# A change to a kernel

A Trainium2 kernel in raw Bass. Each change is traced through the code before it is run; then its result is given, and at the end why.

## The inputs

From the reference program:

~~~python
D_MODEL = 1024
BATCH = 1
SEQ = 256
DEPTH = 2
N_EVEN = (DEPTH + 1) // 2
N_ODD = DEPTH // 2
EPS = 1e-6
GRID_W = 64
MEM_LEN = 256
MEM_HEADS = 4
MEM_HEAD_DIM = 64
MEM_WIDTH = MEM_HEADS * MEM_HEAD_DIM
NA_HEADS = 12
NA_HEAD_DIM = 64
NA_WIDTH = NA_HEADS * NA_HEAD_DIM
NA_WIN_ROWS = 8
NA_WIN_COLS = 16
NA_QBLOCK = 16
NA_BAND = 32
GLA_HEADS = 4
GLA_DK = 96
GLA_DV = 192
GLA_KW = GLA_HEADS * GLA_DK
GLA_VW = GLA_HEADS * GLA_DV
GLA_GATE_RANK = 16
GLA_GATE_NORM = 16.0
GLA_CHUNK = 64
D_FF = 2816
N_EXPERTS = 8
TOP_K = 2
D_FF_EXPERT = 3584
MOE_BLOCK = 256
MIX_WIDTH = NA_WIDTH + MEM_WIDTH
EVEN_IN = 3 * NA_WIDTH + MEM_WIDTH
ODD_IN = 2 * GLA_KW + 2 * GLA_VW + 2 * GLA_GATE_RANK + MEM_WIDTH
kernel_name = "hybrid_natten_gla_moe_encoder"
_drawn_inputs = setup_inputs
def setup_inputs(seed: int = 0) -> dict:
    key = jax.random.key(seed)
    ks = iter(jax.random.split(key, 32))
    D = D_MODEL
    def nrm(shape, scale):
        return scale * jax.random.normal(next(ks), shape, jnp.float32)
    def gain(shape):
        return 1.0 + nrm(shape, 0.02)
    return {
        "x": nrm((BATCH, SEQ, D), 1.0),
        "mem": nrm((BATCH, MEM_LEN, D), 1.0),
        "even_norm1": gain((N_EVEN, D)),
        "even_w_in": nrm((N_EVEN, D, EVEN_IN), D ** -0.5),
        "even_rpb": nrm((N_EVEN, NA_HEADS, 2 * NA_WIN_ROWS - 1, 2 * NA_WIN_COLS - 1), 0.2),
        "even_w_out": nrm((N_EVEN, MIX_WIDTH, D), MIX_WIDTH ** -0.5),
        "even_norm2": gain((N_EVEN, D)),
        "even_w_gate": nrm((N_EVEN, D, D_FF), D ** -0.5),
        "even_w_up": nrm((N_EVEN, D, D_FF), D ** -0.5),
        "even_w_down": nrm((N_EVEN, D_FF, D), D_FF ** -0.5),
        "odd_norm1": gain((N_ODD, D)),
        "odd_w_in": nrm((N_ODD, D, ODD_IN), D ** -0.5),
        "odd_w_gk_fwd": nrm((N_ODD, GLA_GATE_RANK, GLA_KW), GLA_GATE_RANK ** -0.5),
        "odd_b_gk_fwd": nrm((N_ODD, GLA_KW), 0.1),
        "odd_w_gk_bwd": nrm((N_ODD, GLA_GATE_RANK, GLA_KW), GLA_GATE_RANK ** -0.5),
        "odd_b_gk_bwd": nrm((N_ODD, GLA_KW), 0.1),
        "odd_g_norm": gain((N_ODD, GLA_DV)),
        "odd_w_out": nrm((N_ODD, MIX_WIDTH, D), MIX_WIDTH ** -0.5),
        "odd_norm2": gain((N_ODD, D)),
        "odd_w_router": nrm((N_ODD, D, N_EXPERTS), D ** -0.5),
        "odd_w_gate": nrm((N_ODD, N_EXPERTS, D, D_FF_EXPERT), D ** -0.5),
        "odd_w_up": nrm((N_ODD, N_EXPERTS, D, D_FF_EXPERT), D ** -0.5),
        "odd_w_down": nrm((N_ODD, N_EXPERTS, D_FF_EXPERT, D), D_FF_EXPERT ** -0.5),
        "mem_norm": gain((D,)),
        "w_mem_kv": nrm((D, 2 * MEM_WIDTH), D ** -0.5),
        "final_norm": gain((D,)),
    }
def setup_inputs(seed=0):
    import zlib
    import numpy as np
    out = dict(_drawn_inputs(seed))
    spreads = {}
    factors = {'even_norm1': 2.964,
     'odd_b_gk_fwd': 17.678,
     'mem_norm': 8.0,
     'final_norm': 21.973,
     'even_norm2': 5.982,
     'odd_w_gk_fwd': 7.024,
     'odd_w_gk_bwd': 8.0,
     'odd_b_gk_bwd': 8.0,
     'odd_g_norm': 59.508,
     'odd_norm2': 8.0,
     'odd_norm1': 2.762}
    for name, (base, spread) in spreads.items():
        noise = np.random.default_rng([zlib.crc32(name.encode()), seed]).standard_normal(out[name].shape)
        drawn = base * np.exp(spread * noise) if base else spread * noise
        out[name] = __import__('jax').numpy.asarray(drawn.astype(out[name].dtype))
    for name, factor in factors.items():
        out[name] = (out[name] * factor).astype(out[name].dtype)
    return out
~~~

## The kernel

This version passes the check below. Parts that the changes do not touch are left out, as marked.

~~~python
from contextlib import ExitStack
import concourse.bass as bass
from concourse import mybir
ALU = mybir.AluOpType
ACT = mybir.ActivationFunctionType
F32 = mybir.dt.float32
F32R = mybir.dt.float32r
I32 = mybir.dt.int32
U32 = mybir.dt.uint32
AX_X = mybir.AxisListType.X
P = 128
D = 1024
T = 256
TT = T // P
KD = D // P
EPS = 1e-6
HEAD = 64
NA_HEADS, MEM_HEADS = 12, 4
GRID_W = 64
# ... lines 20 to 25 left out
KW, VW = GH * DK, GH * DV
# ... lines 27 to 30 left out
E = 8
# ... lines 32 to 34 left out
CUT = 3
# ... lines 36 to 38 left out
FC = 512
NC = FE // FC
UNIT_SLOTS = 6 * NC
# ... lines 42 to 51 left out
S_OUT0 = S_IN0 + N_IN0
S_FF = S_OUT0 + N_OUT
S_IN1 = S_FF + N_FF
S_OUT1 = S_IN1 + N_IN1
S_MOE = S_OUT1 + N_OUT
# ... lines 57 to 63 left out
BY_HALF = [(t, n) for n in range(2) for t in range(TT)]
BIAS_A, BIAS_B, BIAS_GROUPS = 4, 6, -(-GRID_W // 7)
# ... lines 66 to 82 left out
def ff_slot(kind, c):
    if kind == "down":
        return S_FF + (3 * (c + 1) + 1 if c + 1 < FF_N else 3 * FF_N - 1)
    return S_FF + (0 if c == 0 else 3 * c - 1) + (1 if kind == "up" else 0)
# ... lines 87 to 124 left out
def build(nc, col, tables, shifts, x, mem, gains, rpb, gate_aug, g_norm, router, mem_kv, even_in, even_out,
          even_gate, even_up, even_down, odd_in, odd_out, exp_gate, exp_up, exp_down, out):
    with ExitStack() as ctx:
        def sb(name, shape, dt=F32):
            return ctx.enter_context(nc.sbuf_tensor(name, shape, dt))
        def sem(name):
            return ctx.enter_context(nc.semaphore(name))
        ps = ctx.enter_context(nc.psum_tensor("ps", [P, 8, 512], F32))
# ... lines 133 to 136 left out
        xn = sb("xn", [P, TT, D])
# ... lines 138 to 141 left out
        gain = sb("gain", [P, D])
# ... lines 143 to 147 left out
        rstd = sb("rstd", [P, 6 * TT])
        gain_of = sb("gain_of", [P, 5 * KD])
# ... lines 150 to 155 left out
        slots = nc.dram_tensor("slots", (UCOLS * P, 2), F32, kind="Internal").ap()
        slots_by_unit = slots.rearrange("(u p) w -> p u w", p=P)
# ... lines 158 to 165 stand in the diff
        states = sb("states", [P, 2, 3, DV])
        ARENA = 13464
        rt_sb = states[:].rearrange("p d k n -> p (d k n)")[:, 0:KD * E].rearrange("p (k e) -> p k e", k=KD)
        with nc.sbuf_tensor("memT", [P, 2, KD, T], F32R) as memT:
            memT_hi, memT_lo = memT[:, 0], memT[:, 1]
        arena = sb("arena", [P, ARENA])
        top = [0]
        def take(n):
            a = top[0]
            top[0] += n
            assert top[0] <= ARENA, top[0]
            return arena[:, a:a + n]
# ... lines 178 to 180 left out
        ident, iota = const("ident"), const("iota")
# ... lines 182 to 223 left out
        silu_sb = take(2 * 512).rearrange("p (b n) -> p b n", b=2)
        hid = take(2 * 512).rearrange("p (b n) -> p b n", b=2)
# ... lines 226 to 231 stand in the diff
        gx_hi, gx_lo = xt_hi[:, :, 0:P], xt_lo[:, :, 0:P]
        y_rows = arena[:, r_at + D:r_at + 2 * D]
# ... lines 234 to 242 left out
        def cum_ps(d):
# ... lines 244 to 258 stand in the diff
        r_prods = take(2 * TT * E).rearrange("p (j t e) -> p j t e", j=2, t=TT)
        r_slot = take(2 * TT).rearrange("p (j t) -> p j t", j=2)
        r_m1, r_m2, r_idx, r_gap, r_gap_exp, r_w1 = (take(TT) for _ in range(6))
        r_over, r_number, r_shift = take(E), take(E), take(E)
# ... lines 263 to 269 stand in the diff
            return ps[0:DK, bank, DV * place:DV * (place + 1)]
        landed = [sem(f"landed_{r}") for r in range(RAW)]
        moe_land = [sem(f"moe_land_{q}") for q in range(MOE_SEMS)]
        hi_ready, lo_ready, slot_done = sem("hi_ready"), sem("lo_ready"), sem("slot_done")
        tables_in, rpb_in, mem_in, x_in, gain_in, gains_in, early_in = (
            sem("tables_in"), sem("rpb_in"), sem("mem_in"), sem("x_in"), sem("gain_in"), sem("gains_in"), sem("early_in"))
# ... lines 276 to 284 stand in the diff
        rp_zeroed, rp_parts, bias_mm, bias_ready = sem("rp_zeroed"), sem("rp_parts"), sem("bias_mm"), sem("bias_ready")
        in0_copied_a, in0_copied_v = sem("in0_copied_a"), sem("in0_copied_v")
# ... lines 287 to 292 stand in the diff
        in1_copied_a, in1_copied_v = sem("in1_copied_a"), sem("in1_copied_v")
        gk_zeroed, zT_ready, gate_done, gate_abs, gate_exp, gate_ln, gate_ready = (
            sem("gk_zeroed"), sem("zT_ready"), sem("gate_done"), sem("gate_abs"), sem("gate_exp"),
            sem("gate_ln"), sem("gate_ready"))
        cum_done, blast_ready, decay_ready, exps_done, diff_ready, qk_ready = (
            sem("cum_done"), sem("blast_ready"), sem("decay_ready"),
            sem("exps_done"), sem("diff_ready"), sem("qk_ready"))
        kd_exp, kd_ready, kd_turned, kdt_ready = (
            sem("kd_exp"), sem("kd_ready"), sem("kd_turned"), sem("kdt_ready"))
        state_done, states_ready, at_done, at_ready, o_done, o_squared, o_ms, o_rstd, o_ready = (
# ... lines 303 to 312 stand in the diff
        pick_ready, gathered, gx_hi_ready, gx_lo_ready = (
            sem("pick_ready"), sem("gathered"), sem("gx_hi_ready"), sem("gx_lo_ready"))
        slots_cleared, row_ids_in, slots_ready, slots_kept, slots_in = (
            sem("slots_cleared"), sem("row_ids_in"), sem("slots_ready"), sem("slots_kept"), sem("slots_in"))
        y_half, y_ready, slot_known, h_kept, pool_turn2 = (
            sem("y_half"), sem("y_ready"), sem("slot_known"), sem("h_kept"), sem("pool_turn2"))
        pool_turn, rows_kept, rows_known, rows_in = (
# ... lines 320 to 324 left out
        def _(sp):
# ... lines 326 to 404 left out
            sp.wait_ge(units_ready, 1)
            n_more = sp.value_load(unit_i[0:1, 0:1], min_val=0, max_val=3)
            for i in range(MAX_UNITS - E):
                with sp.If(n_more > i):
# ... lines 409 to 421 stand in the diff
        def _(act):
            cut = [0]
            def high_to(last):
                while cut[0] <= last:
                    n = cut[0]
                    w = slot_width(n)
                    if n < S_MOE:
                        act.wait_ge(landed[n % RAW], 16 * (n // RAW + 1))
                    else:
                        act.wait_ge(moe_land[n - S_MOE], 16)
                    if n >= CUT:
                        act.wait_ge(slot_done, n - CUT + 1)
                    act.activation(w_hi[:, n % CUT, 0:w], raw[:, n % RAW, 0:w], ACT.Copy).then_inc(hi_ready, 1)
                    cut[0] += 1
# ... lines 436 to 438 left out
            def mean_squares(i, src, pieces):
                for t, n in pieces:
                    cols = slice(512 * n, 512 * (n + 1))
                    act.activation(xn[:, t, cols], src[:, t, cols], ACT.Square, scale=float(D) ** -0.5,
                                   accum_out=ss[:, TT * i + t, n:n + 1]).then_inc(sumsq_ready, 1)
            def turned_high(i):
                for b in range(4):
# ... lines 446 to 452 stand in the diff
                for t in tokens:
                    k = TT * i + t
                    act.wait_ge(rstd_ready, k + 1)
                    for n in range(2):
                        cols = slice(512 * n, 512 * (n + 1))
                        act.activation(xn[:, t, cols], src[:, t, cols], ACT.Copy,
                                       scale=rstd[:, k:k + 1]).then_inc(xn_ready[t], 1)
# ... lines 460 to 526 left out
            step(S_OUT0 + 1, mixed=5, turned=6, scored=7)
            mixed_high(6)
# ... lines 529 to 546 stand in the diff
            for c in range(FF_N):
                high_to(ff_slot("gate", c) - 1 + CUT)
                act.wait_ge(slot_done, ff_slot("gate", c) + 1)
                if c >= 2:
# ... lines 551 to 557 stand in the diff
                    act.wait_ge(ff_lo, c - 1)
# ... lines 559 to 645 left out
            for i in range(GH):
# ... lines 647 to 649 left out
                for t in range(TT):
# ... lines 651 to 653 left out
                    act.activation(junk[:, k % 2, :], o_ps(i, t), ACT.Square,
# ... lines 655 to 661 stand in the diff
            def gather_high(v, b):
                act.wait_ge(gathered, v * 2 + (b + 1))
                act.activation(gx_hi[:, 4 * b:4 * b + 4, :],
# ... lines 665 to 671 stand in the diff
                done = [CUT]
# ... lines 673 to 717 left out
        def _(pool):
# ... lines 719 to 739 left out
            for i in range(GH):
                pool.wait_ge(o_squared, TT * (i + 1))
                k = slice(TT * i, TT * (i + 1))
                pool.tensor_scalar(gss[:, 1, k], gss[:, 0, k], 1.0 / DV, EPS, ALU.mult, ALU.add).then_inc(o_ms, 1)
# ... lines 744 to 762 stand in the diff
            pool.wait_ge(slots_ready, 2)
# ... lines 764 to 786 left out
        def _(dve):
            cut = [0]
            own = [0]
            def mark(ins):
                ins.then_inc(dve_own, 1)
                own[0] += 1
            def settle():
                dve.wait_ge(dve_own, own[0])
            def low_to(last):
                while cut[0] <= last:
                    n = cut[0]
                    w = slot_width(n)
                    dve.wait_ge(hi_ready, n + 1)
                    dve.tensor_tensor(w_lo[:, n % CUT, 0:w], raw[:, n % RAW, 0:w],
                                      w_hi[:, n % CUT, 0:w].bitcast(F32), ALU.subtract).then_inc(lo_ready, 1)
                    cut[0] += 1
# ... lines 803 to 805 left out
            def add_eps(i, pieces, tokens=range(TT)):
                for t in tokens:
                    k = TT * i + t
                    dve.wait_ge(sumsq_ready, 4 * i + pieces.index((t, 1)) + 1)
                    dve.tensor_scalar(ss[:, k, 0:1], ss[:, k, 0:1], ss[:, k, 1:2], EPS, ALU.add,
                                      ALU.add).then_inc(eps_added, 1)
            def norm(i, src, tokens):
                for t in tokens:
                    k = TT * i + t
                    dve.wait_ge(rstd_ready, k + 1)
                    for n in range(2):
                        cols = slice(512 * n, 512 * (n + 1))
# ... lines 818 to 824 stand in the diff
                    dve.wait_ge(rstd_ready, k + 1)
                    dve.scalar_tensor_tensor(xn[:, t, cols], src[:, t, cols], rstd[:, k:k + 1], gain[:, cols],
                                             ALU.mult, ALU.mult).then_inc(xn_ready[t], 1)
            def turned_low(i):
                for b in range(4):
# ... lines 830 to 836 stand in the diff
            def scores_shifted(m):
# ... lines 838 to 852 left out
            def probs_scaled(m):
                for a in range(2):
# ... lines 855 to 858 left out
                    for t in range(TT):
                        dve.tensor_scalar(s_a[:, a, t, :], s_a[:, a, t, :], stat[:, n, t, 2:3], None,
                                          ALU.mult).then_inc(probs_ready, 1)
            def mixed_low(m):
                dve.wait_ge(mix_hi, m + 1)
# ... lines 864 to 879 stand in the diff
                    dve.wait_ge(bias_mm, g + 1)
# ... lines 881 to 942 left out
            step(S_IN0 + 4, mixed=0)
# ... lines 944 to 952 stand in the diff
            step(S_IN0 + 9, copies=4, mixed=3, scored=5)
            step(S_OUT0, mixed=4, scored=6)
# ... lines 955 to 959 left out
            for c in range(2):
                for t in range(TT):
                    if t == 0:
                        dve.wait_ge(out_bank, c + 1)
                    else:
# ... lines 965 to 973 stand in the diff
            for c in range(FF_N):
# ... lines 975 to 980 stand in the diff
                dve.wait_ge(ff_sum, 2 * c + 2)
                dve.wait_ge(ff_silu, c + 1)
                dve.tensor_tensor(hid[:, c % 2, :], silu_sb[:, c % 2, :], hid[:, c % 2, :],
                                  ALU.mult).then_inc(ff_hid, 1)
# ... lines 985 to 988 left out
            for q, (t, n) in enumerate(BY_TOKEN):
                if q < 3:
                    dve.wait_ge(ff_bank, q + 1)
# ... lines 992 to 998 stand in the diff
            products(I_Z + 1)
# ... lines 1000 to 1108 left out
            for b in range(3):
                if b == 2:
                    o_norm(GH - 1)
# ... lines 1112 to 1122 stand in the diff
            def over_e(a):
                return a.unsqueeze(2).broadcast_to([P, TT, E])
            def first_of_largest(src, m, cand, idx, onehot):
# ... lines 1126 to 1130 left out
                settle()
                mark(dve.tensor_reduce(idx, cand, AX_X, ALU.min))
# ... lines 1133 to 1149 stand in the diff
            dve.wait_ge(row_ids_in, 16)
            mark(dve.reciprocal(slot_pair[:, 0, :, 1], r_w1))
            settle()
            dve.tensor_tensor(slot_pair[:, 1, :, 1], r_gap_exp, slot_pair[:, 0, :, 1], ALU.mult).then_inc(slots_ready, 1)
            dve.wait_ge(ranks_done, 1)
            dve.wait_ge(masks_ready, 1)
            mark(dve.scalar_tensor_tensor(r_cand, ps[:, 1, 0:TT * E].rearrange("p (t e) -> p t e", t=TT), 1.0,
                                          r_mask, ALU.add, ALU.mult))
            settle()
# ... lines 1159 to 1165 stand in the diff
                                  ps[:, 2 + b, :].rearrange("p (k t) -> p k t", k=4),
                                  gx_hi[:, 4 * b:4 * b + 4, :].bitcast(F32), ALU.subtract
                                  ).then_inc(gx_lo_ready, 1)
            dve.wait_ge(ranks_done, 2)
# ... lines 1170 to 1178 left out
            mark(dve.tensor_copy(unit_f[:, 0:1], r_number[:, E - 1:E]))
            settle()
# ... lines 1181 to 1188 stand in the diff
            settle()
            mark(dve.tensor_scalar(r_shift, r_shift, float(E - 2), float(P), ALU.add, ALU.mult))
# ... lines 1191 to 1199 left out
            dve.tensor_copy(slot_of[:], r_slot).then_inc(slots_ready, 1)
            dve.memset(ss[:, TT * 5:TT * 6, :], 0.0).then_inc(y_ready, 1)
# ... lines 1202 to 1208 stand in the diff
                        dve.wait_ge(hi_ready, u * UNIT_SLOTS + (n + 1))
                        for at, src in moe_raw(done[0]):
                            cols = slice(at, at + src.shape[1])
                            ins = dve.tensor_tensor(w_lo[:, n % CUT, cols], src,
                                                    w_hi[:, n % CUT, cols].bitcast(F32), ALU.subtract)
                        ins.then_inc(lo_ready, 1)
                        done[0] += 1
                def hT_low(i):
# ... lines 1217 to 1223 stand in the diff
                        hT_low(c - 1)
                    if c < NC - 1:
                        low_unit(moe_slot("up", c, 1) + CUT)
                    dve.wait_ge(slot_done, u * UNIT_SLOTS + (S_MOE + moe_slot("up", c, 1) + 1))
# ... lines 1228 to 1242 left out
                gather_low(u + 1, 0)
# ... lines 1244 to 1250 stand in the diff
        def _(pe):
            def mul3(dst, a, b, start, stop, shared=False):
                pe.matmul(dst, a[0], b[0], start=start, stop=False, skip_group_check=shared)
                pe.matmul(dst, a[0], b[1], start=False, stop=False, skip_group_check=shared)
                return pe.matmul(dst, a[1], b[0], start=False, stop=stop, skip_group_check=shared)
# ... lines 1256 to 1258 left out
            def part(pair, *idx):
                return [a[(slice(None),) + idx] for a in pair]
# ... lines 1261 to 1270 stand in the diff
                            ins.then_inc(turned, 1)
            def tokens_of(k, tok):
                return part(xt, k, tok)
# ... lines 1274 to 1280 stand in the diff
                    pe.wait_ge(lo_ready, n + 1)
# ... lines 1282 to 1288 stand in the diff
                            a = part(w, k4, cols)
                            b = left(k, tok)
# ... lines 1291 to 1456 left out
            pe.wait_ge(mix_lo, 8)
# ... lines 1458 to 1469 stand in the diff
                        n = ff_slot(kind, c)
                        w = slot(n, KD)
# ... lines 1472 to 1474 left out
                        for j in range(2):
                            for k in range(KD):
                                if n == S_FF and j == 0 and k % 2 == 0:
                                    pe.wait_ge(xt_lo_ready, 8 + k // 2 + 1)
                                whi, wlo = part(w, k, slice(P * j, P * (j + 1)))
                                dst = ps[:, 2 * (kind == "up") + j, :]
                                pe.matmul(dst, whi, xt_both[:, k], start=(k == 0), stop=False,
# ... lines 1482 to 1493 stand in the diff
                            for j in range(2):
                                ins = mul3(ps[:, 4 + 2 * t + half, :],
# ... lines 1496 to 1610 left out
            def turn_heads(b):
                pe.wait_ge(o_ready, TT * (b + 2))
                for k in (2 * b, 2 * b + 1):
                    for t in range(TT):
                        o = T * (k % 2) + P * t
                        ins = pe.transpose(ps[:, b, o:o + P], o1[:, t, P * k:P * (k + 1)], ident)
                ins.then_inc(o_turned, 1)
# ... lines 1618 to 1622 left out
            for i in range(GH):
# ... lines 1624 to 1637 left out
                for t in range(TT):
# ... lines 1639 to 1641 left out
                    for d in range(2):
                        for half in range(2):
# ... lines 1644 to 1646 left out
                            if 0 <= k <= 2:
                                ins = pe.matmul(ps[CH * half:CH * half + CH, 6 + i % 2, c0:c0 + DV],
                                                qe[0:DK, d, o:o + CH], state_bufs[i % 2][0:DK, d, k, :],
# ... lines 1650 to 1668 stand in the diff
            for dst, second in ((ps[:, 1, E:2 * E], before), (ps[:, 0, 0:E], ones)):
                pe.matmul(dst, ones, r_mask[:, 0, :], start=True, stop=False)
                pe.matmul(dst, second, r_mask[:, 1, :], start=False, stop=True).then_inc(ranks_done, 1)
            def gather(b):
# ... lines 1673 to 1682 stand in the diff
            n_more = pe.value_load(unit_i[0:1, 0:1], min_val=0, max_val=3)
# ... lines 1684 to 1784 left out
~~~

## The check

Each version is built for the chip and then run in the instruction-level simulator with its race detector on. The run must end, and the outputs must be finite and agree with the reference within bounds. A version can fail by a data race, a semaphore race, a deadlock, NaN or inf, wrong values, a read of memory that it has not written, or a refusal by the build. The simulator fills memory that was never written with NaN and refuses most reads of bytes that still belong to an earlier tile.

## Change 1, to the kernel above

~~~diff
--- before.py
+++ after.py
@@ -158,8 +158,7 @@
         row_to = sb("row_to", [P, 1], U32)
         slot_wt = sb("slot_wt", [P, 1])
         h_rows = nc.dram_tensor("h_rows", (T + P, D), F32, kind="Internal").ap()
-        rt_hi = sb("rt_hi", [P, KD, E], F32R)
-        rt_lo = sb("rt_lo", [P, KD, E], F32R)
+        rt_gained = sb("rt_gained", [P, KD, E])
         unit_i = sb("unit_i", [P, 4], I32)
         row_of = sb("row_of", [P, 1], U32)
         xn_rows = nc.dram_tensor("xn_rows", (T + P, D), F32, kind="Internal").ap()
@@ -226,6 +225,7 @@
         pick = take(TT * P).rearrange("p (t s) -> p t s", t=TT)
         u_slot = take(TT * E).rearrange("p (t e) -> p t e", t=TT)
         unit_f = take(4)
+        root_row = arena[:, ARENA - T:ARENA]
         r_at = top[0]
         gx_rows = arena[:, r_at:r_at + D]
         assert r_at + 2 * D <= ARENA - ARENA_PLACES * HALF
@@ -244,15 +244,20 @@
             return ps[0:DK, 6 - 2 * d:8 - 2 * d, :].rearrange("p b (n c) -> p (b n) c", c=CH)
         def mixed(pair, p):
             return pair[0][:, p, :] if p < 4 else pair[1][:, (p - 4) // 2, T * (p % 2):T * (p % 2 + 1)]
+        def turn_ps(i, b):
+            return ps[:, b + 2 if i == 2 else b, :]
         def out0_ps(c, t):
             return ps[:, (0, 1, 6, 7)[2 * c + t], :]
         def o_ps(i, t):
             return ps[:, 6 + i % 2, DV * t:DV * (t + 1)]
+        def turned_ps(bank, tokens):
+            return ps[:, bank, :].rearrange("p (k t) -> p k t", k=2)[:, :, tokens]
         def out_ps(first_bank, c, t):
             return ps[:, 4 + (first_bank + 2 * c + t) % 4, :]
         top[0] = r_at
         def by_expert():
             return take(TT * E).rearrange("p (t e) -> p t e", t=TT)
+        h_turned = arena[:, 0:KD * T].rearrange("p (k t) -> p k t", k=KD)
         r_logit, r_cand, r_rest, r_mask, r_past, r_place = (by_expert() for _ in range(6))
         r_one = take(2 * TT * E).rearrange("p (j t e) -> p j t e", j=2, t=TT)
         r_one1, r_one2 = r_one[:, 0], r_one[:, 1]
@@ -263,7 +268,6 @@
         r_sel = take(3 * E).rearrange("p (j e) -> p j e", j=3)
         r_prod = take(3 * E).rearrange("p (j e) -> p j e", j=3)
         r_sum = take(3)
-        r_logitT = take(T)
         assert top[0] <= ARENA - ARENA_PLACES * HALF
         def STATE_PS(d, k):
             bank, place = ((0, 0), (1, 0), (0, 1))[k] if d == 0 else ((1, 1), (2, 0), (5, 0))[k]
@@ -276,9 +280,8 @@
         gnorm_in, router_in, gate_w_in, stored = (
             sem("gnorm_in"), sem("router_in"), sem("gate_w_in"), sem("stored"))
         half_ready, zT_ones, at_zeroed = sem("half_ready"), sem("zT_ones"), sem("at_zeroed")
-        sumsq_ready, eps_added, rstd_ready, gains_turned, gains_ready, xn_gained = (
-            sem("sumsq_ready"), sem("eps_added"), sem("rstd_ready"), sem("gains_turned"), sem("gains_ready"),
-            sem("xn_gained"))
+        sumsq_ready, eps_added, rstd_ready, gains_turned, gains_ready = (
+            sem("sumsq_ready"), sem("eps_added"), sem("rstd_ready"), sem("gains_turned"), sem("gains_ready"))
         xn_ready = [sem(f"xn_ready_{t}") for t in range(TT)]
         turned, xt_hi_ready, xt_lo_ready = sem("turned"), sem("xt_hi_ready"), sem("xt_lo_ready")
         kv_copied_a, kv_copied_v = sem("kv_copied_a"), sem("kv_copied_v")
@@ -287,6 +290,7 @@
         scores_done, scores_max, probs_exp, probs_ready, probs_turned, probsT_ready, heads_done = (
             sem("scores_done"), sem("scores_max"), sem("probs_exp"), sem("probs_ready"),
             sem("probs_turned"), sem("probsT_ready"), sem("heads_done"))
+        root_spread, root_kept, ff_scaled = sem("root_spread"), sem("root_kept"), sem("ff_scaled")
         mix_hi, mix_lo, out_bank, out_added = sem("mix_hi"), sem("mix_lo"), sem("out_bank"), sem("out_added")
         ff_rest, ff_sum, ff_silu, ff_hid, ff_hi, ff_lo, ff_bank, ff_added = (
             sem("ff_rest"), sem("ff_sum"), sem("ff_silu"), sem("ff_hid"), sem("ff_hi"), sem("ff_lo"), sem("ff_bank"), sem("ff_added"))
@@ -303,10 +307,11 @@
             sem("state_done"), sem("states_ready"), sem("at_done"), sem("at_ready"), sem("o_done"),
             sem("o_squared"), sem("o_ms"), sem("o_rstd"), sem("o_ready"))
         sgn_ready, o_turned = sem("sgn_ready"), sem("o_turned")
-        rt_cut = sem("rt_cut")
+        rt_ready, h_turns, h_copied_a, h_copied_v = (
+            sem("rt_ready"), sem("h_turns"), sem("h_copied_a"), sem("h_copied_v"))
         dve_own = sem("dve_own")
-        logitsT_done, logitsT_copied, logits_done, gap_ready, gap_exp, masks_ready, ranks_done, units_ready = (
-            sem("logitsT_done"), sem("logitsT_copied"), sem("logits_done"), sem("gap_ready"), sem("gap_exp"), sem("masks_ready"),
+        logits_done, gap_ready, gap_exp, masks_ready, ranks_done, units_ready = (
+            sem("logits_done"), sem("gap_ready"), sem("gap_exp"), sem("masks_ready"),
             sem("ranks_done"), sem("units_ready"))
         silu_ready, hid_ready, hid_turned, hT_hi_ready, hT_lo_ready = (
             sem("silu_ready"), sem("hid_ready"), sem("hid_turned"), sem("hT_hi_ready"), sem("hT_lo_ready"))
@@ -409,13 +414,14 @@
                     e = sp.value_load(unit_i[0:1, 1 + i:2 + i], min_val=0, max_val=E - 1)
                     expert_loads((E + i) * UNIT_SLOTS, e)
             expert_loads((n_more + E) * UNIT_SLOTS, 0, count=CUT)
-            sp.wait_ge(xn_gained, 2 * TT)
+            for t in range(TT):
+                sp.wait_ge(xn_ready[t], 8)
             next_gain(5)
             sp.wait_ge(h_kept, (n_more + E) * 16 + 16 * (TT + 1))
             for t in range(TT):
                 sp.dma_start(h[:, t, :], h_rows[P * t:P * (t + 1), :]).then_inc(h_back[t], 16)
             for t in range(TT):
-                sp.wait_ge(xn_ready[t], 12)
+                sp.wait_ge(xn_ready[t], 10)
                 sp.dma_start(out[P * t:P * (t + 1), :], xn[:, t, :]).then_inc(stored, 16)
             sp.wait_ge(stored, 16 * TT)
         @block.scalar
@@ -446,7 +452,7 @@
                     act.wait_ge(turned, 4 * i + b + 1)
                     for k in (2 * b, 2 * b + 1):
                         ins = act.activation((memT_hi if i == 0 else xt_hi)[:, k, :],
-                                             ps[:, b, T * (k % 2):T * (k % 2 + 1)], ACT.Copy,
+                                             turn_ps(i, b)[:, T * (k % 2):T * (k % 2 + 1)], ACT.Copy,
                                              scale=gain_of[:, KD * i + k:KD * i + k + 1])
                     ins.then_inc(xt_hi_ready, 1)
             def norm(i, src, tokens):
@@ -529,18 +535,10 @@
             probs_high(7, 0)
             probs_high(7, 1)
             mixed_high(7)
-            def norm_after_out(i, slot0, added):
-                for c in range(2):
-                    if i == 4:
-                        high_to(slot0 + 2 * c + 1 - c + CUT)
-                    for t in range(TT):
-                        act.wait_ge(out_added, added + 2 * c + t + 1)
-                        mean_squares(i, h, [(t, c)])
-                norm(i, h, range(1))
-                turned_high(i)
-                if i == 2:
-                    high_to(S_FF + 1)
-            norm_after_out(2, S_OUT0, 0)
+            high_to(S_FF + 1)
+            turned_high(2)
+            for q, (t, c) in enumerate(BY_HALF):
+                mean_squares(2, h, [(t, c)])
             def second_part(dst, bank):
                 act.activation(dst.rearrange("p (j t) -> p j t", j=2), ps[:, bank:bank + 2, T:2 * T],
                                ACT.Copy).then_inc(ff_rest, 1)
@@ -551,7 +549,10 @@
                     act.wait_ge(ff_hid, c - 1)
                 second_part(silu_sb[:, c % 2, :], 0)
                 high_to(ff_slot("gate", c) + CUT)
-                act.wait_ge(ff_sum, 2 * c + 1)
+                if c == 0:
+                    act.wait_ge(root_spread, 1)
+                    act.activation(root_row, ps[:, 4, 0:T], ACT.Copy).then_inc(root_kept, 1)
+                act.wait_ge(ff_scaled, c + 1)
                 act.activation(silu_sb[:, c % 2, :], silu_sb[:, c % 2, :], ACT.Silu).then_inc(ff_silu, 1)
                 act.wait_ge(slot_done, ff_slot("up", c) + 1)
                 if c >= 2:
@@ -655,7 +656,22 @@
                                    accum_out=gss[:, 0, k:k + 1]).then_inc(o_squared, 1)
             heads_high(1)
             heads_high(2)
-            norm_after_out(4, S_OUT1, 4)
+            def h_copy(turns, dst, src):
+                act.wait_ge(h_turns, turns)
+                act.activation(dst, src, ACT.Copy).then_inc(h_copied_a, 1)
+            high_to(S_OUT1 + 1 + CUT)
+            for t in range(TT):
+                act.wait_ge(out_added, 4 + t + 1)
+                mean_squares(4, h, [(t, 0)])
+            h_copy(1, h_turned[:, 0:2, :], turned_ps(0, slice(0, T)))
+            high_to(S_OUT1 + 2 + CUT)
+            act.wait_ge(out_added, 4 + 3)
+            mean_squares(4, h, [(0, 1)])
+            for t in range(TT):
+                cols = slice(P * t, P * (t + 1))
+                h_copy(2 + t, h_turned[:, 4:6, cols], turned_ps(2, cols))
+            act.wait_ge(out_added, 4 + 4)
+            mean_squares(4, h, [(1, 1)])
             high_to(S_MOE - 1 + CUT)
             act.wait_ge(gap_ready, 1)
             act.activation(r_gap_exp, r_gap, ACT.Exp).then_inc(gap_exp, 1)
@@ -665,7 +681,11 @@
                                ps[:, 2 + b, :].rearrange("p (k t) -> p k t", k=4),
                                ACT.Copy).then_inc(gx_hi_ready, 1)
             for b in range(2):
-                gather_high(0, b)
+                act.wait_ge(gathered, b + 1)
+                for k in range(4 * b, 4 * b + 4):
+                    ins = act.activation(gx_hi[:, k, :], ps[:, 2 + b, P * (k % 4):P * (k % 4 + 1)], ACT.Copy,
+                                         scale=gain_of[:, 4 * KD + k:4 * KD + k + 1])
+                ins.then_inc(gx_hi_ready, 1)
             act.wait_ge(units_ready, 1)
             n_more = act.value_load(unit_i[0:1, 0:1], min_val=0, max_val=3)
             with act.Fori(0, n_more + E) as u:
@@ -744,19 +764,12 @@
                 pool.wait_ge(o_ms, i + 1)
                 pool.tensor_tensor(gss[:, 2, k], gss[:, 1, k], mhalf[:, 0:TT], ALU.pow).then_inc(o_rstd, 1)
             inverse_root(4)
-            pool.wait_ge(gain_in, 16)
-            pool.wait_ge(turned, 20)
-            for t in range(TT):
-                pool.wait_ge(xn_ready[t], 10)
-                for n in range(2):
-                    cols = slice(512 * n, 512 * (n + 1))
-                    pool.tensor_tensor(xn[:, t, cols], xn[:, t, cols], gain[:, cols], ALU.mult).then_inc(xn_gained, 1)
-            for b in range(TT + 1):
-                pool.wait_ge(xn_gained, 2 * (b % TT + 1))
-                nc.gpsimd.dma_start(xn_rows[P * b:P * (b + 1), :], xn[:, b % TT, :]).then_inc(rows_kept, 16)
             pool.wait_ge(out_added, 8)
             for b in range(TT + 1):
                 nc.gpsimd.dma_start(h_rows[P * b:P * (b + 1), :], h[:, b % TT, :]).then_inc(h_kept, 16)
+            for b in range(TT + 1):
+                pool.wait_ge(xn_ready[b % TT], 8)
+                nc.gpsimd.dma_start(xn_rows[P * b:P * (b + 1), :], xn[:, b % TT, :]).then_inc(rows_kept, 16)
             nc.gpsimd.memset(mhalf[:, 4:5], 0.0).then_inc(pool_turn, 1)
             nc.gpsimd.memset(mhalf[:, 5:6], 0.0).then_inc(pool_turn2, 1)
             pool.wait_ge(slots_cleared, 16)
@@ -818,7 +831,7 @@
                         dve.tensor_scalar(xn[:, t, cols], src[:, t, cols], rstd[:, k:k + 1], None, ALU.mult
                                           ).then_inc(xn_ready[t], 1)
             def norm_gained(i, src):
-                dve.wait_ge(gain_in, 32)
+                dve.wait_ge(gain_in, 16 * (i - 3))
                 for t, n in BY_TOKEN:
                     cols = slice(512 * n, 512 * (n + 1))
                     k = TT * i + t
@@ -830,7 +843,7 @@
                     dve.wait_ge(xt_hi_ready, 4 * i + b + 1)
                     hi, lo = (memT_hi, memT_lo) if i == 0 else (xt_hi, xt_lo)
                     for k in (2 * b, 2 * b + 1):
-                        ins = dve.scalar_tensor_tensor(lo[:, k, :], ps[:, b, T * (k % 2):T * (k % 2 + 1)],
+                        ins = dve.scalar_tensor_tensor(lo[:, k, :], turn_ps(i, b)[:, T * (k % 2):T * (k % 2 + 1)],
                                                        gain_of[:, KD * i + k:KD * i + k + 1], hi[:, k, :].bitcast(F32),
                                                        ALU.mult, ALU.subtract)
                     ins.then_inc(xt_lo_ready, 1)
@@ -864,16 +877,16 @@
                 p = PAIRS0[m]
                 dve.tensor_tensor(mixed((xt_lo, hT_lo), p), ps[:, 5, 0:T], mixed((xt_hi, hT_hi), p).bitcast(F32),
                                   ALU.subtract).then_inc(mix_lo, 1)
-            def add_out(slot0, banks, first_bank):
-                for c in range(2):
-                    low_to(slot0 + 2 * c + CUT)
-                    for t in range(TT):
-                        if t == 0:
-                            dve.wait_ge(out_bank, banks + c + 1)
-                        else:
-                            dve.wait_ge(slot_done, slot0 + 2 * c + 2)
-                        hs = h[:, t, 512 * c:512 * (c + 1)]
-                        dve.tensor_tensor(hs, hs, out_ps(first_bank, c, t), ALU.add).then_inc(out_added, 1)
+            def add_out(c, t):
+                if t == 0:
+                    dve.wait_ge(out_bank, 2 + c + 1)
+                else:
+                    dve.wait_ge(slot_done, S_OUT1 + 2 * c + 2)
+                hs = h[:, t, 512 * c:512 * (c + 1)]
+                dve.tensor_tensor(hs, hs, out_ps(0, c, t), ALU.add).then_inc(out_added, 1)
+            def h_copy(turns, dst, src):
+                dve.wait_ge(h_turns, turns)
+                dve.tensor_copy(dst, src).then_inc(h_copied_v, 1)
             def bias_copy(g0, g1):
                 for g in range(g0, g1):
                     n = min(7, GRID_W - 7 * g)
@@ -944,9 +957,9 @@
             step(S_IN0 + 5, copies=2, mixed=1)
             bias_copy(8, BIAS_GROUPS)
             dve.wait_ge(router_in, 16)
-            dve.tensor_copy(rt_hi[:], rt_sb[:]).then_inc(rt_cut, 1)
-            dve.wait_ge(rt_cut, 1)
-            dve.tensor_tensor(rt_lo[:], rt_sb[:], rt_hi[:].bitcast(F32), ALU.subtract).then_inc(rt_cut, 1)
+            dve.tensor_tensor(rt_gained[:], rt_sb[:], gain_of[:, 4 * KD:5 * KD].unsqueeze(2).broadcast_to([P, KD, E]),
+                              ALU.mult).then_inc(rt_ready, 1)
+            dve.wait_ge(bias_ready, BIAS_GROUPS)
             step(S_IN0 + 6, scored=2)
             step(S_IN0 + 7, copies=3, scored=3)
             step(S_IN0 + 8, mixed=2, scored=4)
@@ -965,9 +978,8 @@
                         dve.wait_ge(slot_done, S_OUT0 + 3 + c)
                     hs = h[:, t, 512 * c:512 * (c + 1)]
                     dve.tensor_tensor(hs, hs, out0_ps(c, t), ALU.add).then_inc(out_added, 1)
+            turned_low(2)
             add_eps(2, BY_HALF)
-            norm(2, h, range(1, TT))
-            turned_low(2)
             def both_parts(dst, bank):
                 d = dst.rearrange("p (j t) -> p j t", j=2)
                 dve.tensor_tensor(d, ps[:, bank:bank + 2, 0:T], d, ALU.add).then_inc(ff_sum, 1)
@@ -975,6 +987,13 @@
                 low_to(ff_slot("gate", c) - 1 + CUT)
                 dve.wait_ge(ff_rest, 2 * c + 1)
                 both_parts(silu_sb[:, c % 2, :], 0)
+                if c == 0:
+                    low_to(ff_slot("gate", c) + CUT)
+                    dve.wait_ge(root_kept, 1)
+                dve.wait_ge(ff_sum, 2 * c + 1)
+                gate = silu_sb[:, c % 2, :].rearrange("p (j t) -> p j t", j=2)
+                dve.tensor_tensor(gate, gate, root_row.unsqueeze(1).broadcast_to([P, 2, T]),
+                                  ALU.mult).then_inc(ff_scaled, 1)
                 low_to(ff_slot("gate", c) + CUT)
                 dve.wait_ge(ff_rest, 2 * c + 2)
                 both_parts(hid[:, c % 2, :], 2)
@@ -992,7 +1011,9 @@
                 else:
                     dve.wait_ge(slot_done, S_IN1)
                 hs = h[:, t, 512 * n:512 * (n + 1)]
-                dve.tensor_tensor(hs, hs, ps[:, 4 + 2 * t + n, :], ALU.add).then_inc(ff_added, 1)
+                k = 2 * TT + t
+                dve.scalar_tensor_tensor(hs, ps[:, 4 + 2 * t + n, :], rstd[:, k:k + 1], hs, ALU.mult, ALU.add
+                                         ).then_inc(ff_added, 1)
             add_eps(3, BY_TOKEN)
             norm(3, h, range(1, TT))
             turned_low(3)
@@ -1112,11 +1133,18 @@
                 dve.wait_ge(mix_hi, 10 + b + 1)
                 dve.tensor_tensor(xt_lo[:, 2 * b:2 * b + 2, :], ps[:, b, :].rearrange("p (k t) -> p k t", k=2),
                                   xt_hi[:, 2 * b:2 * b + 2, :].bitcast(F32), ALU.subtract).then_inc(mix_lo, 1)
-            add_out(S_OUT1, 2, 0)
-            add_eps(4, BY_HALF)
-            norm(4, h, range(1, TT))
-            turned_low(4)
-            low_to(S_MOE - 2 + CUT)
+            low_to(S_OUT1 + CUT)
+            for t in range(TT):
+                add_out(0, t)
+            low_to(S_OUT1 + 1 + CUT)
+            h_copy(1, h_turned[:, 2:4, :], turned_ps(1, slice(0, T)))
+            add_out(1, 0)
+            h_copy(2, h_turned[:, 6:8, 0:P], turned_ps(3, slice(0, P)))
+            low_to(S_OUT1 + 2 + CUT)
+            add_out(1, 1)
+            add_eps(4, BY_HALF, range(1))
+            h_copy(3, h_turned[:, 6:8, P:T], turned_ps(3, slice(P, T)))
+            add_eps(4, BY_HALF, range(1, TT))
             i8 = iota[:, 0:E]
             def over_t(a, n=E):
                 return a.unsqueeze(1).broadcast_to([P, TT, n])
@@ -1133,17 +1161,18 @@
                 settle()
                 mark(dve.tensor_tensor(onehot, cand, over_e(idx), ALU.is_equal))
                 settle()
-            dve.wait_ge(logitsT_done, 1)
-            dve.tensor_copy(r_logitT[0:E], ps[0:E, 0, 0:T]).then_inc(logitsT_copied, 1)
             dve.wait_ge(logits_done, 1)
-            mark(dve.tensor_copy(r_logit, ps[:, 0, 0:TT * E].rearrange("p (t e) -> p t e", t=TT)))
+            mark(dve.tensor_copy(r_logit, ps[:, 0:TT, 0:E]))
             settle()
             first_of_largest(r_logit, r_m1, r_cand, r_idx, r_one1)
             mark(dve.scalar_tensor_tensor(r_rest, r_one1, NEG, r_logit, ALU.mult, ALU.add))
             settle()
             first_of_largest(r_rest, r_m2, r_cand, r_idx, r_one2)
-            dve.tensor_tensor(r_gap, r_m2, r_m1, ALU.subtract).then_inc(gap_ready, 1)
             dve.tensor_tensor(r_mask, r_one1, r_one2, ALU.add).then_inc(masks_ready, 1)
+            mark(dve.tensor_tensor(r_gap, r_m2, r_m1, ALU.subtract))
+            settle()
+            dve.wait_ge(rstd_ready, 5 * TT)
+            dve.tensor_tensor(r_gap, r_gap, rstd[:, 4 * TT:5 * TT], ALU.mult).then_inc(gap_ready, 1)
             dve.wait_ge(gap_exp, 1)
             mark(dve.tensor_scalar(r_w1, r_gap_exp, 1.0, None, ALU.add))
             settle()
@@ -1159,7 +1188,9 @@
             mark(dve.tensor_scalar(u_slot, r_cand, -1.0, None, ALU.add))
             settle()
             for t in range(TT):
-                dve.tensor_scalar(pick[:, t, :], iota, u_slot[:, t, 0:1], None, ALU.is_equal).then_inc(pick_ready, 1)
+                k = 4 * TT + t
+                dve.tensor_scalar(pick[:, t, :], iota, u_slot[:, t, 0:1], rstd[:, k:k + 1], ALU.is_equal, ALU.mult
+                                  ).then_inc(pick_ready, 1)
             def gather_low(v, b):
                 dve.wait_ge(gx_hi_ready, v * 2 + (b + 1))
                 dve.tensor_tensor(gx_lo[:, 4 * b:4 * b + 4, :],
@@ -1181,8 +1212,15 @@
             mark(dve.tensor_reduce(unit_f[:, 1:4], r_prod, AX_X, ALU.add))
             settle()
             dve.tensor_copy(unit_i[:], unit_f).then_inc(units_ready, 1)
+            low_to(S_MOE - 1 + CUT)
             for b in range(2):
-                gather_low(0, b)
+                dve.wait_ge(gx_hi_ready, b + 1)
+                for k in range(4 * b, 4 * b + 4):
+                    ins = dve.scalar_tensor_tensor(gx_lo[:, k, :], ps[:, 2 + b, P * (k % 4):P * (k % 4 + 1)],
+                                                   gain_of[:, 4 * KD + k:4 * KD + k + 1], gx_hi[:, k, :].bitcast(F32),
+                                                   ALU.mult, ALU.subtract)
+                ins.then_inc(gx_lo_ready, 1)
+            norm_gained(4, h)
             mark(dve.tensor_tensor(r_shift, r_number, i8, ALU.subtract))
             mark(dve.tensor_scalar(r_past, u_slot, float(P) - 0.5, None, ALU.is_gt))
             mark(dve.scalar_tensor_tensor(r_place, over_t(i8), float(P), u_slot, ALU.mult, ALU.add))
@@ -1202,7 +1240,7 @@
             dve.wait_ge(units_ready, 1)
             n_more = dve.value_load(unit_i[0:1, 0:1], min_val=0, max_val=3)
             with dve.Fori(0, n_more + E) as u:
-                done = [CUT - 1]
+                done = [CUT]
                 def low_unit(last):
                     while done[0] <= last:
                         n = S_MOE + done[0]
@@ -1217,7 +1255,6 @@
                     dve.wait_ge(hT_hi_ready, u * NC + (i + 1))
                     dve.tensor_tensor(hT_lo[:, i % 2, :], ps[:, 4, :], hT_hi[:, i % 2, :].bitcast(F32),
                                       ALU.subtract).then_inc(hT_lo_ready, 1)
-                low_unit(CUT - 1)
                 for c in range(NC):
                     if c >= 1:
                         low_unit(moe_slot("gate", c, 1) + CUT)
@@ -1244,7 +1281,7 @@
                 low_unit(UNIT_SLOTS - 1)
                 gather_low(u + 1, 1)
                 low_unit(moe_slot("down", NC - 2, 1) + CUT)
-                low_unit(UNIT_SLOTS - 2 + CUT)
+                low_unit(UNIT_SLOTS - 1 + CUT)
             add_eps(5, BY_TOKEN)
             norm_gained(5, h)
         @block.tensor
@@ -1261,10 +1298,11 @@
             xt = (xt_hi, xt_lo)
             hT = (hT_hi, hT_lo)
             def turn(i):
+                norms = i if i < 2 else i - 1
                 for t in range(TT):
                     for k in range(KD):
                         if k % 4 == 0:
-                            pe.wait_ge(xn_ready[t], 2 * i + k // 4 + 1)
+                            pe.wait_ge(xn_ready[t], 2 * norms + k // 4 + 1)
                         o = T * (k % 2) + P * t
                         ins = pe.transpose(ps[:, k // 2, o:o + P], xn[:, t, P * k:P * (k + 1)], ident)
                         if t == 1 and k % 2 == 1:
@@ -1274,7 +1312,7 @@
             def mixed_of(k, tok):
                 return part(xt, k, tok) if k < 6 else part(hT, 0, slice(T * (k - 6) + tok.start, T * (k - 6) + tok.stop))
             def project(n0, groups, fresh=None, bank_done=None, halves=range(2), before_last=None, second=(),
-                        left=tokens_of):
+                        left=tokens_of, last_in=0):
                 for half in halves:
                     n = n0 + half
                     w = slot(n, 4)
@@ -1282,7 +1320,7 @@
                     if fresh is not None:
                         pe.wait_ge(*fresh[half])
                     for g, (dst, form, tok, cols) in enumerate(groups):
-                        if before_last is not None and half == 0 and g == len(groups) - 1:
+                        if before_last is not None and half == last_in and g == len(groups) - 1:
                             before_last()
                         for k4 in range(4):
                             k = 4 * half + k4
@@ -1458,12 +1496,22 @@
             out0_products(2, range(3, 4))
             out0_products(3, range(3, 4))
             pe.wait_ge(tables_in, 16)
-            def project_out(slot0, first_bank, fresh, before_last=None, left=tokens_of):
-                for c in range(2):
-                    project(slot0 + 2 * c, [(out_ps(first_bank, c, t), "by token", tok[t], slice(0, 512))
-                                            for t in range(TT)], fresh=fresh if c == 0 else None,
-                            bank_done=out_bank, before_last=before_last if c == 0 else None, left=left)
-            turn(2)
+            def turn_added():
+                for n in range(2):
+                    for t in range(TT):
+                        pe.wait_ge(out_added, 2 * n + t + 1)
+                        for k in range(4 * n, 4 * n + 4):
+                            o = T * (k % 2) + P * t
+                            ins = pe.transpose(turn_ps(2, k // 2)[:, o:o + P], h[:, t, P * k:P * (k + 1)], ident)
+                            if t == 1 and k % 2 == 1:
+                                ins.then_inc(turned, 1)
+            def spread_roots():
+                pe.wait_ge(rstd_ready, 3 * TT)
+                for t in range(TT):
+                    k = 2 * TT + t
+                    ins = pe.matmul(ps[:, 4, tok[t]], rstd[:, k:k + 1].broadcast_to([P, P]), ident, start=True, stop=True)
+                ins.then_inc(root_spread, 1)
+            turn_added()
             for c in range(FF_N + 1):
                 if c < FF_N:
                     for kind in ("gate", "up"):
@@ -1482,12 +1530,16 @@
                                           skip_group_check=True)
                                 ins = pe.matmul(dst[:, T:2 * T], wlo, xt_hi[:, k], start=False, stop=(k == KD - 1),
                                                 skip_group_check=True)
+                            if n == S_FF + 1 and j == 0:
+                                spread_roots()
                         ins.then_inc(slot_done, 1)
                 if c >= 1:
                     i = c - 1
                     n = ff_slot("down", i)
                     w = slot(n, 2)
                     pe.wait_ge(lo_ready, n + 1)
+                    if i == 0:
+                        pe.wait_ge(root_kept, 1)
                     pe.wait_ge(ff_lo, i + 1)
                     for t in range(TT):
                         for half in range(2):
@@ -1650,19 +1702,36 @@
                                                 start=False, stop=True, skip_group_check=True)
                 ins.then_inc(o_done, 1)
             turn_heads(1)
-            project_out(S_OUT1, 0, [(mix_lo, 12), (mix_lo, 13)], before_last=lambda: turn_heads(2), left=mixed_of)
-            turn(4)
-            pe.wait_ge(rt_cut, 2)
-            pe.wait_ge(xt_hi_ready, 20)
-            for k in range(KD):
-                if k % 2 == 0:
-                    pe.wait_ge(xt_lo_ready, 16 + k // 2 + 1)
-                ins = mul3(ps[0:E, 0, 0:T], part((rt_hi, rt_lo), k), part(xt, k), k == 0, k == KD - 1)
-            ins.then_inc(logitsT_done, 1)
-            pe.wait_ge(logitsT_copied, 1)
-            for t in range(TT):
-                ins = pe.transpose(ps[:, 0, E * t:E * (t + 1)], r_logitT[0:E, tok[t]], ident[0:E, 0:E])
-            ins.then_inc(logits_done, 1)
+            def project_out(c, halves, fresh=None, before_last=None, last_in=0):
+                project(S_OUT1 + 2 * c, [(out_ps(0, c, t), "by token", tok[t], slice(0, 512)) for t in range(TT)],
+                        fresh=fresh, bank_done=out_bank, halves=halves, before_last=before_last, left=mixed_of,
+                        last_in=last_in)
+            def turn_h(t, ks, added):
+                pe.wait_ge(out_added, added)
+                for k in ks:
+                    o = T * (k % 2) + P * t
+                    ins = pe.transpose(ps[:, k // 2, o:o + P], h[:, t, P * k:P * (k + 1)], ident)
+                return ins
+            def router_products(t, ks, copied):
+                pe.wait_ge(h_copied_a, copied)
+                pe.wait_ge(h_copied_v, copied)
+                for k in ks:
+                    ins = pe.matmul(ps[:, t, 0:E], h_turned[:, k, tok[t]], rt_gained[:, k, :],
+                                    start=(k == 0), stop=(k == KD - 1))
+                return ins
+            def first_of_router():
+                pe.wait_ge(rt_ready, 1)
+                for t in range(TT):
+                    router_products(t, range(0, 4), 1)
+                turn_h(0, range(4, 8), 4 + 3).then_inc(h_turns, 1)
+            project_out(0, range(2), fresh=[(mix_lo, 12), (mix_lo, 13)], before_last=lambda: turn_heads(2))
+            project_out(1, range(1))
+            turn_h(0, range(0, 4), 4 + 1)
+            turn_h(1, range(0, 4), 4 + 2).then_inc(h_turns, 1)
+            project_out(1, range(1, 2), before_last=first_of_router, last_in=1)
+            router_products(0, range(4, 8), 2)
+            turn_h(1, range(4, 8), 4 + 4).then_inc(h_turns, 1)
+            router_products(1, range(4, 8), 3).then_inc(logits_done, 1)
             pe.wait_ge(masks_ready, 1)
             before, ones = const("before"), const("ones")
             pe.matmul(ps[:, 1, 0:E], before, r_mask[:, 0, :], start=True, stop=True)
@@ -1673,10 +1742,9 @@
                 pe.wait_ge(pick_ready, 2)
                 for k in range(4 * b, 4 * b + 4):
                     for t in range(TT):
-                        ins = pe.matmul(ps[:, 2 + b, P * (k % 4):P * (k % 4 + 1)], xn[:, t, P * k:P * (k + 1)],
+                        ins = pe.matmul(ps[:, 2 + b, P * (k % 4):P * (k % 4 + 1)], h[:, t, P * k:P * (k + 1)],
                                         pick[:, t, :], start=(t == 0), stop=(t == 1))
                 ins.then_inc(gathered, 1)
-            pe.wait_ge(xn_gained, 2 * TT)
             for b in range(2):
                 gather(b)
             pe.wait_ge(units_ready, 1)
~~~

### Trace

1. Hunks in order.
 - `rt_hi`/`rt_lo` become `rt_gained`, F32 [P, 8, 8].
 - `root_row` is the last 256 arena columns; `h_turned` is arena columns 0 to 2047; `r_logitT` goes.
 - `turn_ps` maps i=2 to banks 2 to 5; `turned_ps` is a view of one bank.
 - Semaphores: four removed, seven added.
 - SP: waits `xn_ready` 8 and 10.
 - ACT: `turned_high(2)` precedes the squares; root copy; h copies; gained first gather.
 - Pool: gain multiply removed, the DMAs reordered.
 - DVE: `norm_gained(4)`, root scaling, `add_out(c, t)`, h copies, logits read from two banks, weighted `pick`, one more cut before the unit loop.
 - PE: `turn_added`, `spread_roots`, router on raw h, gather from h.

2. Do the `xn_ready` counts fit? Norms 0, 1, 3, 4 and 5 remain, each adding 2 per token: 2, 4, 6, 8, 10. `norms = i if i < 2 else i - 1` makes `turn(3)` wait for 5 and 6. SP waits 8 before `next_gain(5)` and 10 before the store. `gain_in` is 16*(4-3)=16, then 32. `turned` totals 8 after norms 0 and 1, 12 after `turn_added`, 16 after `turn(3)`; `turned_high(3)` waits 13 to 16. All counts fit.

3. `turn_added`: is a bank written while still read? It waits `out_added` 1 to 4 and writes banks 2 and 3, then 4 and 5, while DVE reads `out0_ps` banks 0, 1, 6, 7. Bank 5 was last read by `mixed_low`, and PE waited `mix_lo` 8. The first gate product writes banks 0 and 1 after `xt_lo_ready` 9, which DVE raises after its four adds. The up product at banks 2 and 3 follows a gate product that waited up to 12, so those reads are over too.

4. ACT's `mean_squares(2, ...)` loop has no `out_added` wait. Can it read h too early? It follows `turned_high(2)`, which waits `turned` 12; PE raises that after `pe.wait_ge(out_added, 4)`. The sum order follows BY_HALF, and `add_eps(2, BY_HALF)` waits 8+3 and 8+4. Ordered.

5. Can the root exchange deadlock? For c=0, ACT runs `high_to(S_FF+2)`, needing `slot_done` S_FF, already reached by the output products. It waits for gate, runs `second_part`, then `high_to(S_FF+3)`, needing S_FF+1. Only then does it wait `root_spread`. PE reaches `spread_roots` after up j=0; `ff_slot("up",0)` is S_FF+1, whose lo DVE cut in `low_to(S_FF+2)`. Roots come from Pool after `add_eps(2)`, which DVE issued before the loop. DVE sums gate, cuts S_FF+3 (already high), waits `root_kept` and `ff_sum` 1, multiplies, and raises `ff_scaled` 1, which releases Silu. For c=1 `ff_sum` is 3, `ff_scaled` 2. No cycle; later trips need no root wait.

6. Bank 4: PE writes roots after all `turned_low(2)` reads; ACT copies; the first down product waits `root_kept` before writing banks 4 to 7. No collision. The product `sum_p rstd[p]*ident[p,n]` gives rstd[n] on every partition. Both operands are F32, and the stationary view only repeats a column. Silu receives gate times root, and the down sum is multiplied by the token's root per partition, giving the normalised result. DVE's `rstd` read there is ordered through `root_kept`.

7. Does `root_row` overlap live data? It lies in the tail reserved by `ARENA_PLACES * HALF`. The loads that fill that tail, and arena uses between attention and the GLA part, are in left-out lines. The same holds for who occupied columns 0 to 2047 before `h_turned`, and for `const`. No printed line shows a clash: `silu_sb`/`hid` uses in the units come after the router, and `pick` and the `r_*` scratch are written after `logits_done`, when `h_turned` is consumed.

8. Output products, PE against DVE and ACT. Slots S_OUT1 and S_OUT1+1 fill banks 4 and 5; `turn_heads(2)` writes bank 2 during the first. Half 1 waits `mix_lo` 13. Slot S_OUT1+2 starts banks 6 and 7. `turn_h(0)` and `turn_h(1)` wait `out_added` 5 and 6 and write banks 0 and 1, whose head reads ended at `mix_lo` 12. DVE cuts S_OUT1+3 before those adds and S_OUT1+4 before its copy; ACT makes the latter high after `slot_done` S_OUT1+2. All can proceed.

9. Does `first_of_router` wait for something behind itself? It runs before group t=1 of slot S_OUT1+3, waits both copy counters at 1, and then `out_added` 7. DVE gets there with `out_bank` 4, which belongs to the t=0 group; the increment line is left out, but t=1 alone is waited through `slot_done`, so the t=0 group is its natural producer. DVE has read bank 6 before PE goes on to write banks 2, 3 and 7. Next, `router_products(0, 4..8, 2)` waits ACT's bank 2 copy and DVE's bank 3 copy, so `turn_h(1, 4..8)` may rewrite those banks. It waits `out_added` 8, for which DVE needs `slot_done` S_OUT1+4, already raised. The final copies are 3 and 3. No cycle.

10. Could bank 0 or 1 lose partial sums between router halves? After the start at k=0, only banks 2, 3 and 7 are written until k=7. The Trainium skill's PSUM page says a starting matmul clears flags in its own bank; none other starts there.

11. Routing: unscaled logits keep each token's order, since rstd is positive. The gap is multiplied after `rstd_ready` 10 and before `gap_ready`, with `settle()` between the subtract and the multiply. `r_mask` comes after both one-hots settled.

12. First gather: `pick` carries rstd, h is raw, ACT scales by `gain_of[4*KD+k]`, and DVE subtracts hi from the same scaled value. Banks 2 and 3 are free because the copies were waited. The later `norm_gained(4)` writes xn with root and gain; Pool waits `xn_ready` 8 and then stores `xn_rows`. DVE reaches it without needing Pool's later work.

13. h is reloaded by SP after `xn_ready` 8; `norm_gained(4)` follows DVE's gather reads, which follow `gathered`, so PE, ACT and DVE reads of h are finished. `h_kept` covers the DMA reads.

14. Cuts: low ends at S_MOE+1 after the adds, then S_MOE+2 through the added `low_to`. The loop starts at CUT and ends at UNIT_SLOTS+2, where the old next trip began. The extra last-trip cut has data from `count=CUT` loads, and ACT already starts at CUT.

15. `rt_gained` replaces the `rt_cut` waits; the new `bias_ready` wait restores the DVE-to-DVE ordering for the bias that those waits gave. The skill's Vector page names a semaphore as one of the things that make such a read safe, and one is present. `bias_copy(8, BIAS_GROUPS)` supplies the last counts. Three more semaphores net, and SBUF shrinks.

16. Every exchange traced closes. The riskiest new access is PE's rewriting of banks 2 and 3 by `turn_h(1, 4..8)`, closed by the two waits on `h_copied_a` and `h_copied_v`. The residual doubt is who else uses the arena ranges of `root_row` and `h_turned`. The forecast is a pass.

Verdict before the run: it passes the check (chance of passing: 77 in 100).

### Result

The version passed the check. It also gave the right result on a Trainium2 chip.

## Why change 1 passed

A near version failed with a data race:

~~~text
RaceCondition: Single-core race (core 0)
READ(arena) without proper synchronization with prior op WRITE(arena) which is DVE instruction #73, but this READ is only synchronized with DVE instructions through #70.
Prior Instruction I-2626 : DVE TensorTensor wait:S[bias_mm]>=9 out=[dt.float32@arena_set+4152:[[13464, 128], [64, 72], [1, 7]]] in=[dt.float32@ps_set+3072:[[4096, 128], [1, 72], [72, 7]], dt.float32@cst_set+184:[[992, 128], [0, 72], [1, 7]]] op=AluOpType.add  update:S[bias_ready]++1
[cut]
~~~

From that version to this one:

~~~diff
--- before.py
+++ after.py
@@ -960,4 +960,5 @@
             dve.tensor_tensor(rt_gained[:], rt_sb[:], gain_of[:, 4 * KD:5 * KD].unsqueeze(2).broadcast_to([P, KD, E]),
                               ALU.mult).then_inc(rt_ready, 1)
+            dve.wait_ge(bias_ready, BIAS_GROUPS)
             step(S_IN0 + 6, scored=2)
             step(S_IN0 + 7, copies=3, scored=3)
~~~

The most fragile place is a read that follows DVE's own writes to the bias region of `arena`. The old code held `dve.wait_ge(rt_cut, 1)` on DVE, met by a DVE instruction issued after `bias_copy(8, BIAS_GROUPS)`. The change deletes that wait, since one multiply into `rt_gained` replaces the two-step cut. The line that restores the order is `dve.wait_ge(bias_ready, BIAS_GROUPS)`.

The near version differs only by lacking that line. Its message names the writer: the DVE TensorTensor that waited `bias_mm` >= 9 and raises `bias_ready`, DVE instruction #73, while a later read of `arena` was synchronized only through #70. `BIAS_GROUPS` is -(-64 // 7) = 10, so this write is group index 8, the first of `bias_copy(8, BIAS_GROUPS)`. The part of the message shown does not print the reader or its engine; likely it is a DVE score-bias read in the following `step`, whose body is left out.

The rule is the skill's Vector page: the pipeline drain does not make a same-engine read-after-write safe, and a semaphore is one of the things that does. If the reader is on DVE, the checker's message applies it. With the wait, all 10 increments have arrived before `step(S_IN0 + 6, scored=2)`.

The version also gave the right result on the chip. The near version on a chip: not run.

The trace in hindsight. The forecast was right. Step 15 decided it: it saw that removing the `rt_cut` waits also removed DVE-to-DVE ordering for the bias, and that the new `bias_ready` wait restores it. Step 16 ranked another access riskiest: "The riskiest new access is PE's rewriting of banks 2 and 3"; the near version's race was on the bias part of `arena`.

Step 10 holds: group t=0 of slot `S_OUT1 + 3` fills bank 6 before `first_of_router` runs, so between the two router halves PE writes only banks 2, 3 and 7 besides the router's own banks 0 and 1.

Step 7 rested on left-out lines; the pass settles its overlap doubt for the simulator, and step 9's `out_bank` increment likewise.

To carry over. When a change deletes a wait along with the work it served, check which earlier writes on the same DVE queue that wait also ordered, and find the wait that now covers them before the next read.
